# A change to a kernel

A Trainium2 kernel in raw Bass. Each change is traced through the code before it is run; then its result is given, and at the end why.

## The inputs

From the reference program:

~~~python
D_MODEL = 1024
BATCH = 1
SEQ = 256
DEPTH = 2
DEC_BATCH = 1
DEC_SEQ = 64
PAST_LEN = 256
CHUNK = 64
D_PLE = 256
N_ATT = (DEPTH + 1) // 2
N_REC = DEPTH // 2
HEAD_DIM = 64
FOX_HEADS = 8
Q_BLOCK = 128
SWA_HEADS = 8
SWA_KV_HEADS = 2
SWA_GROUP = SWA_HEADS // SWA_KV_HEADS
WINDOW = 128
WINDOW_CHUNKS = WINDOW // CHUNK
ML_HEADS = 4
ML_QK = 128
ML_V = 256
D_FF = 4096
CONV_W = 3
EPS = 1e-6
NEG = -1e30
ATT_SIZES = (FOX_HEADS * HEAD_DIM, FOX_HEADS * HEAD_DIM, FOX_HEADS * HEAD_DIM, FOX_HEADS, SWA_HEADS * HEAD_DIM, SWA_KV_HEADS * HEAD_DIM, SWA_KV_HEADS * HEAD_DIM)
REC_SIZES = (ML_HEADS * ML_QK, ML_HEADS * ML_QK, ML_HEADS * ML_V, ML_HEADS, ML_HEADS, ML_HEADS * ML_V)
ATT_IN = 3 * FOX_HEADS * HEAD_DIM + FOX_HEADS + SWA_HEADS * HEAD_DIM + 2 * SWA_KV_HEADS * HEAD_DIM
REC_IN = 2 * ML_HEADS * ML_QK + 2 * ML_HEADS * ML_V + 2 * ML_HEADS
ATT_OUT = (FOX_HEADS + SWA_HEADS) * HEAD_DIM
REC_OUT = ML_HEADS * ML_V
~~~

The reference program's inputs, by name, type and shape:

~~~text
x_prompt: float32 [1, 256, 1024]
x_sample: float32 [1, 64, 1024]
p_prompt: float32 [2, 1, 256, 256]
p_sample: float32 [2, 1, 64, 256]
cache_fox_k: float32 [1, 1, 256, 8, 64]
cache_fox_v: float32 [1, 1, 256, 8, 64]
cache_fox_logf: float32 [1, 1, 256, 8]
cache_swa_k: float32 [1, 1, 128, 2, 64]
cache_swa_v: float32 [1, 1, 128, 2, 64]
state_mlstm_c: float32 [1, 1, 4, 128, 256]
state_mlstm_n: float32 [1, 1, 4, 128]
state_mlstm_m: float32 [1, 1, 4]
state_ffn_conv: float32 [2, 1, 2, 4096]
ln_mix_pre: float32 [2, 1024]
ln_mix_post: float32 [2, 1024]
ln_ffn_pre: float32 [2, 1024]
ln_ffn_post: float32 [2, 1024]
w_att_in: float32 [1, 1024, 2312]
fox_fb: float32 [1, 8]
swa_sink: float32 [1, 8]
w_att_out: float32 [1, 1024, 1024]
w_rec_in: float32 [1, 1024, 3080]
rec_ig_b: float32 [1, 4]
rec_fg_b: float32 [1, 4]
rec_norm: float32 [1, 1024]
w_rec_out: float32 [1, 1024, 1024]
w_ffn_up: float32 [2, 1024, 8192]
ffn_conv_w: float32 [2, 3, 4096]
ffn_conv_b: float32 [2, 4096]
w_ffn_down: float32 [2, 4096, 1024]
w_ple: float32 [2, 256, 1024]
w_ple_gate: float32 [2, 1024, 1024]
~~~

## The kernel

This version passes the check below. Parts that the changes do not touch are left out, as marked.

~~~python
from contextlib import ExitStack
import concourse.bass as bass
from concourse import mybir
ACT = mybir.ActivationFunctionType
ALU = mybir.AluOpType
F32 = mybir.dt.float32
F32R = mybir.dt.float32r
X = mybir.AxisListType.X
P = 128
D = 1024
KT = D // P
TP, TS = 256, 64
T = TP + TS
FF = 4096
FT = FF // P
# ... lines 16 to 18 left out
MH, DK, DV = 4, 128, 256
EPS = 1e-6
NEG = -1e30
R = 4
# ... lines 23 to 29 left out
UNITS, at = {}, 0
for l, n_in in ((0, len(ATT_COLS)), (1, len(REC_COLS))):
    for name, n in ((f"in{l}", n_in), (f"out{l}", 8), (f"ple_a{l}", 1), (f"up{l}", 2 * FT), (f"down{l}", FT), (f"ple_b{l}", 1), (f"gate{l}", 8)):
        UNITS[name] = at
        at += n
N_UNITS = at
AHEAD = 3
# ... lines 37 to 66 left out
def group_order():
# ... lines 68 to 81 left out
    for l in range(2):
        if l:
            for e in recurrent_events():
                if e[0] == "unit":
# ... lines 86 to 97 left out
        ple = [(f"ple{l}", i) for i in range(8)]
        o += [("Cp", h) for h in range(MH)] + ple[0:4] if l else ple[0:4]
        o += [(f"up{l}", i) for i in range(2 * FT)]
        o += [(f"down{l}", i) for i in range(8)] + ple[4:8]
        o += [(f"gate{l}", i) for i in range(8)]
    return o
GROUPS = {key: n for n, key in enumerate(group_order())}
assert len(GROUPS) == len(group_order())
def group_banks():
    fixed = {("pt_e", 7): 4, ("pt_o", 7): 5, ("pt_s", 7): 6}
# ... lines 108 to 113 stand in the diff
        b = fixed.get(key)
        if b is None:
            k = int(key[0] in upper)
            b = 4 * k + turn[k] % 4
            turn[k] += 1
        banks.append(b)
        previous.append(last.get(b))
        last[b] = n
    return banks, previous
BANKS, PREVIOUS = group_banks()
NORMS = {f"{stage}{l}": 4 * l + i for l in range(2) for i, stage in enumerate(("mixpre", "mixpost", "ffnpre", "ffnpost"))}
DIRECT = 2
WHOLE = tuple(stage for stage in NORMS if not stage.startswith("ffnpost"))
ADDED = {stage: range(DIRECT + 1 if stage.startswith("ffnpre") else 1, KT if stage in WHOLE else KT - 1) for stage in NORMS}
def added(stage, n):
    return sum(len(ADDED[s]) for s in NORMS if NORMS[s] < NORMS[stage]) + n
def eights(stage, j):
    return 8 * (NORMS[stage] // 2) + j + 1
def encoder_step(nc, I, O):
    ctx = ExitStack()
    with ctx:
# ... lines 135 to 137 left out
        def sem(name):
            if name not in made:
                made[name] = ctx.enter_context(nc.semaphore(name))
            return made[name]
        ARENA = 2 * FT * T * 4
        arena = sb("arena", [P, ARENA // 4])
        nc_at = nc.alloc_sbuf_tensor_at
        base = nc.sbuf_base - ARENA
# ... lines 146 to 200 left out
        Y = scratch("Y", [P, 2, 3, DV])
# ... lines 202 to 204 left out
        G = scratch("G", [P, T])
# ... lines 206 to 211 left out
        hH = sb("hH", [P, KT, T], F32R)
        hL = sb("hL", [P, KT, T], F32R)
        mix = sb("mix", [P, KT, T])
        sqb = sb("sqb", [P, KT, T])
        raw = sb("raw", [P, R, D])
        wh = sb("wh", [P, R, D], F32R)
        wl = sb("wl", [P, R, D], F32R)
        gp = sb("gp", [P, 2, T + 4])
        cv = sb("cv", [P, 2, T + 2])
        us = sb("us", [P, 2, T])
        fb = sb("fb", [P, 2, T])
        obuf = fb
        lfz = [us[0:8, 0, :], us[0:8, 1, :], fb[0:8, 0, :]]
        zi, zf, zl, lf1 = us[0:4, 0, :], us[0:4, 1, :], fb[0:4, 0, :], fb[0:4, 1, :]
        Brow, mu = cv[0:4, 0, 0:T], cv[0:4, 1, 0:T]
        Frow = cv[:].rearrange("p s t -> p (s t)")[0:8, 0:TP + PAST + TS]
        rstd = sb("rstd", [P, T])
        PC = sb("PC", [P, 2, P])
        NC = sb("NC", [P, 2, P])
        cs = sb("cs", [P, 4, FT])
        peH = sb("peH", [P, 4, T], F32R)
        peL = sb("peL", [P, 4, T], F32R)
        wnH = sb("wnH", [P, KT, 8], F32R)
        wnL = sb("wnL", [P, KT, 8], F32R)
        wide0 = sb("wide0", [P, KT, 40], F32R)
        ple_a = sb("ple_a", [P, 2, T])
        ident = sb("ident", [P, P])
        ones = sb("ones", [P, P])
        cst = sb("cst", [P, 6])
        mark = sb("mark", [1, 1])
        ms = sb("ms", [P, 3])
        rcol = sb("rcol", [P, 3])
# ... lines 244 to 249 stand in the diff
        def gid(name, i=0):
            return GROUPS[name, i]
        def gbank(g):
            return bank[BANKS[g]]
        def done(g):
            return bank_done[BANKS[g]]
        READ = {}
        def read_by(name, signal, n, earlier=0):
            for i in range(n):
# ... lines 259 to 265 left out
        for l in range(2):
# ... lines 267 to 272 left out
            for i in range(2 * FT):
                READ[gid(f"up{l}", i)] = (("us" if i % 2 else "gp") + str(l), i // 2 + 1)
# ... lines 275 to 286 left out
        for gi in range(len(GROUPS)):
# ... lines 288 to 290 left out
        def bank_free(eng, g):
            if PREVIOUS[g] is not None:
                name, value = READ[PREVIOUS[g]]
                eng.wait_ge(sem(name), value)
        def bank_full(eng, g, it=0):
            signal, value = FULL[g]
            eng.wait_ge(signal, value + it)
        def x_added(eng, stage, j):
            eng.wait_ge(sem("x_vector"), KT * (NORMS[stage] // 2) + j + 1)
        def add_squares(eng, ops, stage, tiles=range(KT)):
            base = ADDED[stage][0] - 1
            for n, j in enumerate(ADDED[stage]):
                if j not in tiles:
                    continue
                eng.wait_ge(sem("sq"), 8 * NORMS[stage] + j + 1)
                if n:
                    eng.wait_ge(sem("sq_added"), added(stage, n))
                ops.tensor_tensor(sqb[:, base, :], sqb[:, base, :], sqb[:, j, :], ALU.add).then_inc(sem("sq_added"), 1)
# ... lines 309 to 313 left out
        def _(sp):
            def load(u):
                if u >= R:
                    sp.wait_ge(lo_ready, u - R + 1)
                sp.dma_start(raw[:, u % R, :], I["weights"][u]).then_inc(raw_landed[u % R], 16)
            def looped_loads(u0, n):
                with sp.Fori(0, n // R) as it:
                    for s in range(R):
                        u = u0 + s
                        sp.wait_ge(lo_ready, it * R + (u - R + 1))
                        src = I["weights"][bass.ds(it * R + u, 1)].rearrange("a p c -> (a p) c")
                        sp.dma_start(raw[:, u % R, :], src).then_inc(raw_landed[u % R], 16)
# ... lines 326 to 332 left out
            def first_loads():
# ... lines 334 to 337 left out
                sp.dma_start(bcol[:], I["bias"]).then_inc(sem("ld_bias"), 16)
# ... lines 339 to 365 left out
        def _(pool):
# ... lines 367 to 369 left out
            def link(ins):
                n[0] += 1
                ins.then_inc(ch, 1)
# ... lines 373 to 394 left out
            g.memset(gp[:], 0.0).then_inc(sem("const2"), 1)
# ... lines 396 to 403 left out
            for l in range(2):
                if l == 0:
                    def spread_queries(s):
                        pool.wait_ge(sem("in_read0"), 3 + s if s < 4 else 7 + 3 * (s - 4))
                        tile = 4 + s if s < 4 else s - 4
                        g.tensor_copy(QB[0:64, s, 0:64], mix[0:64, tile, TP:T]).then_inc(sem("queries"), 1)
                        g.tensor_copy(QB[64:128, s, 64:128], mix[64:128, tile, TP:T]).then_inc(sem("queries"), 1)
                    pool.wait_ge(sem("PT_zero"), 1)
                    pool.wait_ge(sem("in_read0"), 1)
                    for group in range(2):
                        for half in range(2):
                            g.tensor_copy(kdup[64 * half:64 * half + 64, group, :], kplain[64 * group:64 * group + 64, :]).then_inc(sem("keys_doubled"), 1)
# ... lines 416 to 432 left out
                else:
# ... lines 434 to 456 left out
                    for e in recurrent_events():
                        if e[0] == "W":
# ... lines 459 to 461 left out
                            g.tensor_tensor(mix[:, h, TP:T], mix[:, h, TP:T], sdec[:, h, :], ALU.mult).then_inc(sem("q_scaled"), 1)
                        elif e[0] == "Y":
                            h = e[1]
                            pool.wait_ge(sem("Yvar"), h + 1)
                            g.tensor_tensor(yf["w"][:, h % 2, :], yf["v"][:, h % 2, :], cst[:, 2:5], ALU.pow).then_inc(sem("Yroot"), 1)
# ... lines 467 to 479 left out
                def ffn_round(it):
                    for s in range(2):
                        pool.wait_ge(sem(f"gelu{l}"), it * 2 + (s + 1))
                        pool.wait_ge(sem(f"us{l}"), it * 2 + (s + 1))
# ... lines 484 to 493 left out
                pool.wait_ge(sem(f"f{l}"), FT)
# ... lines 495 to 498 left out
        def _(pe):
            mmul = nc.tensor.matmul
            trans = nc.tensor.transpose
            def block3(u, k, out, rh, rl, first, last, end):
                a, b = wh[:, u % R, k * P:(k + 1) * P], wl[:, u % R, k * P:(k + 1) * P]
                mmul(out, a, rh[:, k, :], start=first, stop=False)
                mmul(out, a, rl[:, k, :], start=False, stop=False)
                m = mmul(out, b, rh[:, k, :], start=False, stop=last)
                if end:
                    m.then_inc(unit_used, 1)
            def unit(u, out, rh, rl, first=True, last=True, hook=None, it=0, ks=range(8)):
                if 0 in ks:
                    pe.wait_ge(lo_ready, it + (u + 1))
                for k in ks:
                    if hook:
                        hook(k)
                    block3(u, k, out, rh, rl, first and k == 0, last and k == 7, k == 7)
            def ahead(us, gs, rh, rl, hi_wait, lo_wait, summed=None):
                for k in range(8):
                    hi_wait(k)
                    if summed and 2 <= k < DIRECT + 2:
                        pe.wait_ge(sem("sq"), 8 * NORMS[summed] + k - 1)
                        tile_sums(k - 2, k == 2)
                    for u, gi in zip(us, gs):
                        if k == 0:
                            bank_free(pe, gi)
                            pe.wait_ge(lo_ready, u + 1)
                        for w in (wh, wl):
                            mmul(gbank(gi)[:, 0:T], w[:, u % R, k * P:(k + 1) * P], rh[:, k, :], start=w is wh and k == 0, stop=False)
                    lo_wait(k)
                    for u, gi in zip(us, gs):
# ... lines 530 to 535 stand in the diff
                for t, c in enumerate((0, P, T - P)):
                    m = mmul(bank[4][:, t:t + 1], sqb[:, j, c:c + P], ones[:, 0:1], start=first and t == 0, stop=last, skip_group_check=True)
                if last:
                    m.then_inc(sem("sq_sum"), 1)
            def stats(stage):
                base = ADDED[stage][0] - 1
                pe.wait_ge(sem("sq_added"), added(stage, len(ADDED[stage])))
                tile_sums(base, base == 0, stage in WHOLE)
                if stage not in WHOLE:
                    pe.wait_ge(sem("sq"), 8 * NORMS[stage] + KT)
                    tile_sums(KT - 1, False, True)
# ... lines 547 to 553 stand in the diff
            pe.wait_ge(sem("const"), 1)
            pe.wait_ge(sem("const_step"), 3)
            for i in range(WARM):
                mmul(bank[7][:, 0:P], ones[:], ident[:], start=True, stop=True)
            def first_units():
                out = [gbank(gid("in0", i))[:, 0:T] for i in range(FIRST)]
                def hi_hi(i, k):
                    if k == 0:
                        bank_free(pe, gid("in0", i))
                        pe.wait_ge(hi_ready, i + 1)
                    pe.wait_ge(sem("h_hi"), k + 1)
                    mmul(out[i], wh[:, i, k * P:(k + 1) * P], hH[:, k, :], start=k == 0, stop=False)
                def lo_hi(i, k):
                    if k == 0:
                        pe.wait_ge(lo_ready, i + 1)
                    mmul(out[i], wl[:, i, k * P:(k + 1) * P], hH[:, k, :], start=False, stop=False)
                def hi_lo(i, k):
                    pe.wait_ge(sem("h_lo"), k + 1)
                    m = mmul(out[i], wh[:, i, k * P:(k + 1) * P], hL[:, k, :], start=False, stop=k == 7)
                    if k == 7:
                        m.then_inc(unit_used, 1)
# ... lines 575 to 619 left out
            def out_block(l, i, at):
                gi, u = gid(f"out{l}", i), UNITS[f"out{l}"] + i
                pe.wait_ge(sem(f"o_lo{l}"), at + 1)
                if at == 0:
                    bank_free(pe, gi)
                    pe.wait_ge(lo_ready, u + 1)
# ... lines 626 to 754 left out
            def input_recurrent():
                for e in recurrent_events():
                    name, a = e[0], e[1:]
                    if name == "unit":
                        if a[0] == 0:
                            ahead([UNITS["in1"], UNITS["in1"] + 1], [gid("in1", 0), gid("in1", 1)], hH, hL, *prenorm_waits("mixpre1"))
# ... lines 761 to 775 left out
                    elif name == "spread":
# ... lines 777 to 781 left out
                        mmul(gbank(gi)[:, 0:T], selM[:, h:h + 1].to_broadcast([P, P]), NM[:], start=True, stop=True).then_inc(done(gi), 1)
                    elif name == "W":
# ... lines 784 to 790 left out
                        mmul(b[:, 384:448], k[:, T - P:T], q[:, TP:T], start=True, stop=True).then_inc(done(gi), 1)
# ... lines 792 to 814 left out
                        pe.wait_ge(sem("P"), h + 1)
# ... lines 816 to 827 left out
                    elif name == "Cs":
# ... lines 829 to 832 left out
                        mmul(gbank(gi)[:, 0:DV + 1], Kg[:, h, 2, :], Vaug[:, h, 2, :], start=True, stop=True).then_inc(done(gi), 1)
# ... lines 834 to 842 left out
            for l in range(2):
# ... lines 844 to 854 left out
                def ple_blocks(first, end):
                    for i in range(first, end):
                        gi = gid(f"ple{l}", i)
                        bank_free(pe, gi)
                        u = UNITS[f"ple_{'ab'[i // 4]}{l}"]
                        pe.wait_ge(lo_ready, u + 1)
                        out = gbank(gi)[:, 0:T]
                        for k in range(2):
                            c = k * 512 + (i % 4) * P
                            a, b = wh[:, u % R, c:c + P], wl[:, u % R, c:c + P]
                            mmul(out, a, peH[:, 2 * l + k, :], start=k == 0, stop=False)
                            mmul(out, a, peL[:, 2 * l + k, :], start=False, stop=False)
                            m = mmul(out, b, peH[:, 2 * l + k, :], start=False, stop=k == 1)
                        m.then_inc(unit_used if i % 4 == 3 else done(gi), 1)
                if l == 1:
                    pe.wait_ge(sem("C_new"), MH)
                if l == 1:
                    prompt_state(0)
                    stats(f"mixpost{l}")
                    prompt_state(1)
                    spread_rms(f"mixpost{l}")
                    prompt_state(2)
                    prompt_state(3)
                    ple_blocks(0, 4)
                else:
                    ple_blocks(0, 1)
                    stats(f"mixpost{l}")
                    ple_blocks(1, 2)
# ... lines 883 to 896 stand in the diff
                for i in range(8):
                    gi = gid(f"down{l}", i)
                    bank_free(pe, gi)
                    for q in range(4):
                        unit(u0 + 4 * i + q, gbank(gi)[:, 0:T], FH[:, 8 * q:8 * q + 8, :], FL[:, 8 * q:8 * q + 8, :], q == 0, q == 3,
                             hook=(lambda k: pe.wait_ge(sem(f"f_lo{l}"), 8 * q + k + 1)) if i == 0 else None)
                stats(f"ffnpost{l}")
                ple_blocks(4, 5)
                spread_rms(f"ffnpost{l}")
                ple_blocks(5, 8)
                u0 = UNITS[f"gate{l}"]
                ahead(range(u0, u0 + AHEAD), [gid(f"gate{l}", i) for i in range(AHEAD)], OH, OL,
                      lambda k: pe.wait_ge(sem("xs_hi"), 8 * l + k + 1), lambda k: pe.wait_ge(sem("xs_lo"), 8 * l + k + 1))
                for i in range(AHEAD, 8):
                    gi = gid(f"gate{l}", i)
                    bank_free(pe, gi)
                    unit(u0 + i, gbank(gi)[:, 0:T], OH, OL)
        @block.scalar
        def _(act):
            A = nc.scalar.activation
            act.dma_start(NC[:], I["norms"]).then_inc(sem("ld_norms"), 16)
            def hi(u, it=None):
                if it is None:
                    if u >= N_UNITS:
                        return
                    act.wait_ge(raw_landed[u % R], 16 * (u // R + 1))
                    if u >= R:
                        act.wait_ge(unit_used, u - R + 1)
                else:
# ... lines 926 to 931 stand in the diff
            def table(function):
                A(mark[:], mark[:], function)
            def prenorm(l, j, col):
                A(hH[:, j, :], xT[:, j, :], ACT.Copy, scale=NC[:, l, col + j:col + j + 1]).then_inc(sem("h_hi"), 1)
                A(sqb[:, j, :], xT[:, j, :], ACT.Square).then_inc(sem("sq"), 1)
            def tok_copy(name, i):
                gi = gid(name, i)
                b = gbank(gi)
                bank_full(act, gi)
                dst, c = (Stok, P) if i == 0 else (Vtok, (i - 1) * P)
                A(dst[:, :, c:c + P], b[:, 0:3 * P].rearrange("p (t c) -> p t c", c=P), ACT.Copy).then_inc(sem(f"{name}_read"), 1)
            def weights(s):
                b = s % 2
                for i, (_, _, c, w) in enumerate(pieces(s)):
                    act.wait_ge(sem("s_moved"), 5 * s + i + 1)
                    A(S_sb[:, b, c:c + w], S_sb[:, b, c:c + w], ACT.Exp, scale=-1.0, bias=nmax[:, b, i:i + 1],
# ... lines 948 to 951 left out
            def pt_copy(s):
# ... lines 953 to 956 left out
                A(PTe[:], gbank(gi)[:, 0:384], ACT.Copy).then_inc(sem("pt_e"), 1)
# ... lines 958 to 961 left out
                A(PTs[TS:P, n * P:(n + 1) * P], gbank(gi)[TS:P, n * P:(n + 1) * P], ACT.Copy).then_inc(sem("pt_s"), 1)
            def o_hi(s):
                gi = gid("o", s)
                bank_full(act, gi)
                A(OH[:, K_ORDER[s], :], gbank(gi)[:, 0:T], ACT.Copy).then_inc(sem("o_hi0"), 1)
            def input_attention():
# ... lines 968 to 970 left out
                for j in range(KT):
                    act.wait_ge(sem(f"ld_x{j // 2}"), 16)
                    A(hH[:, j, :], xT[:, j, :], ACT.Copy, scale=NC[:, 0, 64 + j:65 + j]).then_inc(sem("h_hi"), 1)
# ... lines 974 to 978 left out
                for j in range(KT):
                    A(sqb[:, j, :], xT[:, j, :], ACT.Square).then_inc(sem("sq"), 1)
# ... lines 981 to 987 left out
                A(wnH[:], wnr[:, 1], ACT.Copy).then_inc(sem("narrow_hi"), 1)
                for r0 in range(0, P, 32):
                    ins = A(selR[r0:r0 + 8, :], ident[0:8, 0:8], ACT.Copy)
                ins.then_inc(sem("sel"), 1)
                act.wait_ge(sem("sel"), 1)
                A(selS[:], selR[0:40, :].bitcast(F32).unsqueeze(2).to_broadcast([40, NH, 64]), ACT.Copy).then_inc(sem("sel"), 1)
                hi(6)
                hi(7)
                for name, i in attention_events():
                    if name == "u":
                        hi(i + R)
                    elif name == "S":
                        weights(i)
                        if i == 0:
                            act.wait_ge(sem("ld_pe"), 16)
                            A(peH[:].rearrange("p a t -> p (a t)"), pef[:].rearrange("p a t -> p (a t)"), ACT.Copy).then_inc(sem("pe_hi"), 1)
                    elif name == "PT":
                        pt_copy(i)
                        if i == 1:
                            act.wait_ge(sem("lf_abs"), 1)
                            A(lfz[1], lfz[1], ACT.Exp, scale=-1.0).then_inc(sem("lf_exp"), 1)
                            act.wait_ge(sem("lf_exp"), 1)
                            A(lfz[1], lfz[1], ACT.Ln, bias=cst[0:8, 1:2]).then_inc(sem("lf_ln"), 1)
                        elif i == 2:
                            act.wait_ge(sem("Frow"), 1)
                            A(FrowR[0:8, :], Frow, ACT.Copy)
                            A(FrowR[64:72, :], Frow, ACT.Copy).then_inc(sem("Frow_hi"), 1)
                    elif name == "vt":
                        tok_copy(name, i)
                    elif name == "narrow":
                        gi = gid("narrow0", 0)
                        bank_full(act, gi)
                        A(lfz[1], gbank(gi)[32:40, 0:T], ACT.Copy).then_inc(sem("z_parts"), 1)
                    elif name == "o":
                        o_hi(i)
            def input_recurrent():
                u0 = UNITS["in1"]
                act.wait_ge(sem("M_zero"), 1)
                for i, (part, c) in enumerate(((wnH, 0), (wnH, 4), (wnL, 0), (wnL, 4))):
                    ins = A(wide[:, :, 32 * i:32 * i + 4], part[:, :, c:c + 4].bitcast(F32), ACT.Copy)
                ins.then_inc(sem("wide"), 1)
                A(selM[0:4, :], ident[0:4, 0:4], ACT.Copy)
                A(selM[32:36, :], ident[0:4, 0:4], ACT.Copy).then_inc(sem("sel_M"), 1)
                for e in recurrent_events():
# ... lines 1032 to 1034 left out
                    elif name == "unit":
                        i = a[0]
                        hi(u0 + i + R)
                        if i == 3:
                            act.wait_ge(sem("lf_abs"), 2)
                            A(zl, zl, ACT.Exp, scale=-1.0).then_inc(sem("lf_exp"), 1)
                            act.wait_ge(sem("lf_exp"), 2)
                            A(zl, zl, ACT.Ln, bias=cst[0:4, 1:2]).then_inc(sem("lf_ln"), 1)
                        elif i == 4:
                            act.wait_ge(sem("mu_ready"), 1)
                            A(NM[0:4, :], mu, ACT.Copy, scale=-1.0).then_inc(sem("mu_hi"), 1)
# ... lines 1046 to 1049 left out
                    elif name == "rows":
                        act.wait_ge(sem("rows_read"), 1)
                        A(tokG[:, 0:2, 32:36], tokG[:, 0:2, 32:36], ACT.Exp, scale=-1.0)
                        A(tokG[TS:P, 2, 32:36], tokG[TS:P, 2, 32:36], ACT.Exp, scale=-1.0).then_inc(sem("m_scales"), 1)
                    elif name == "narrow":
                        gi = gid("narrow1", 0)
                        bank_full(act, gi)
                        for part, dst in ((32, zf), (96, zl), (64, zi)):
                            ins = A(dst, gbank(gi)[part:part + 4, 0:T], ACT.Copy)
                        ins.then_inc(sem("z_parts"), 1)
                    elif name == "spread":
# ... lines 1061 to 1065 left out
                        A(sdec[:, h, :], gbank(gi)[:, TP:T], ACT.Exp, bias=m0[:, h:h + 1]).then_inc(sem("sdec"), 1)
                        for t, (c, w) in enumerate(((0, TP), (TP, P), (384, TS))):
                            rows = TURNED[t][1]
                            ins = A(Dm[rows, h, c:c + w], Dm[rows, h, c:c + w], ACT.Exp, bias=tokG[rows, t, h:h + 1])
                        ins.then_inc(sem("D"), 1)
                    elif name == "ktok":
# ... lines 1072 to 1074 left out
                        act.wait_ge(sem("D"), h + 1)
                        for t, last in enumerate((TP - 1, 383, 447)):
                            rows = TURNED[t][1]
                            ins = A(Kg[rows, h, t, :], gbank(gi)[rows, t * P:(t + 1) * P], ACT.Copy, scale=Dm[rows, h, last:last + 1])
                        ins.then_inc(sem("Kg"), 1)
                    elif name == "vtok":
# ... lines 1081 to 1083 left out
                        A(Vaug[:, h, 0:2, 0:DV], gbank(gi)[:, :].rearrange("p (t c) -> p t c", t=2), ACT.Copy).then_inc(sem("vtok_read"), 1)
                        gi = gid("vtok", 2 * h + 1)
                        bank_full(act, gi)
                        A(Vaug[TS:P, h, 2, 0:DV], gbank(gi)[TS:P, 0:DV], ACT.Copy).then_inc(sem("vtok_read"), 1)
# ... lines 1088 to 1096 left out
                    elif name == "heads":
                        for v in range(2):
                            j = 2 * a[0] + v
                            act.wait_ge(sem("mo_f"), j + 1)
                            A(OH[:, j, :], obuf[:, v, :], ACT.Copy).then_inc(sem("o_hi1"), 1)
            for l in range(2):
# ... lines 1103 to 1106 left out
                for i in range(8):
                    gi = gid(f"out{l}", i)
                    bank_full(act, gi)
                    A(sqb[:, i, :], gbank(gi)[:, 0:T], ACT.Square).then_inc(sem("sq"), 1)
                    A(mix[:, i, :], gbank(gi)[:, 0:T], ACT.Copy, scale=NC[:, l, 72 + i:73 + i]).then_inc(sem("mixed"), 1)
                    hi(UNITS[f"out{l}"] + i + R)
                    if i == 6:
                        table(ACT.Sqrt)
                root(f"mixpost{l}")
                def prompt_state(h):
                    gi = gid("Cp", h)
                    bank_full(act, gi)
                    A(Cp[:, h, :], gbank(gi)[:, 0:DV + 1], ACT.Copy).then_inc(sem("Cp"), 1)
                def ple_copy(i):
                    gi = gid(f"ple{l}", i)
                    bank_full(act, gi)
                    A(ple_a[:, i, :] if i < 2 else sqb[:, i, :], gbank(gi)[:, 0:T], ACT.Copy).then_inc(sem("ple_sb"), 1)
                if l == 1:
                    for h in range(2):
                        prompt_state(h)
                else:
                    ple_copy(0)
                    ple_copy(1)
                for j in range(KT):
                    if l == 1 and j == 1:
                        prompt_state(2)
# ... lines 1133 to 1149 stand in the diff
                    for s in range(2):
                        if s or not first:
                            hi(u0 + 2 * s + R, it)
                        act.wait_ge(sem(f"gp{l}"), it * 2 + (s + 1))
                        j = it * 2 + s
                        A(cv[:, s, :], gp[:, s, 2:T + 4], ACT.Identity, scale=PC[:, l, bass.ds(j + 64, 1)],
                          bias=PC[:, l, bass.ds(j + 96, 1)]).then_inc(sem(f"cv{l}"), 1)
                        act.wait_ge(sem(f"conv{l}"), it * 4 + (2 * s + 2))
                        A(cv[:, s, :], cv[:, s, :], ACT.Gelu_apprx_tanh).then_inc(sem(f"gelu{l}"), 1)
                        if s or not first:
                            hi(u0 + 2 * s + 1 + R, it)
                        act.wait_ge(sem(f"f{l}"), it * 2 + (s + 1))
                        A(FH[:, bass.ds(j, 1), :].rearrange("p a t -> p (a t)"), fb[:, s, :], ACT.Copy).then_inc(sem(f"f_hi{l}"), 1)
                ffn_round(0, True)
                with act.Fori(1, FT // 2) as it:
                    ffn_round(it)
                u0 = UNITS[f"down{l}"]
                for i in range(8):
                    for q in range(4):
                        if q == 3:
                            gi = gid(f"down{l}", i)
                            bank_full(act, gi)
                            A(sqb[:, i, :], gbank(gi)[:, 0:T], ACT.Square).then_inc(sem("sq"), 1)
                            A(mix[:, i, :], gbank(gi)[:, 0:T], ACT.Copy, scale=NC[:, l, 88 + i:89 + i]).then_inc(sem("ffn_mixed"), 1)
# ... lines 1174 to 1178 left out
                def x_hi(i):
                    x_added(act, f"ffnpost{l}", i)
                    A(OH[:, i, :], xT[:, i, :], ACT.Copy).then_inc(sem("xs_hi"), 1)
# ... lines 1182 to 1199 left out
                if l == 0:
                    act.wait_ge(sem("x_out0"), 8)
                    prenorm(1, 7, 64)
                    table(ACT.Sqrt)
        @block.vector
        def _(dve):
            V = nc.vector
            def lo(u, it=None):
                if it is None:
                    if u >= N_UNITS:
                        return
                    dve.wait_ge(hi_ready, u + 1)
                else:
                    dve.wait_ge(hi_ready, it * 4 + (u + 1))
                V.tensor_tensor(wl[:, u % R, :], raw[:, u % R, :], wh[:, u % R, :].bitcast(F32), ALU.subtract).then_inc(lo_ready, 1)
            def prenorm_lo(stage, l, j, col):
                dve.wait_ge(sem("h_hi"), eights(stage, j))
                V.scalar_tensor_tensor(out=hL[:, j, :], in0=xT[:, j, :], scalar=NC[:, l, col + j:col + j + 1],
                                       in1=hH[:, j, :].bitcast(F32), op0=ALU.mult, op1=ALU.subtract).then_inc(sem("h_lo"), 1)
            def inverse_root(stage):
                dve.wait_ge(sem("root"), NORMS[stage] + 1)
# ... lines 1221 to 1227 stand in the diff
                    lo(between[0])
# ... lines 1229 to 1235 stand in the diff
                        lo(between[j + 1])
                    if j >= lag:
                        low(j - lag)
                for j in range(KT - lag, KT):
                    low(j)
                lo(between[KT])
            def scaled(l, i, dst, rows=slice(0, P), factor=None, src_rows=None, last=True, name=None):
                sr = src_rows or rows
                src = gbank(gid(name or f"in{l}", i))[sr, 0:T]
                if factor is None:
                    ins = V.tensor_tensor(dst, src, rstd[sr, :], ALU.mult)
                else:
                    ins = V.scalar_tensor_tensor(out=dst, in0=src, scalar=factor, in1=rstd[sr, :], op0=ALU.mult, op1=ALU.mult)
                if last:
                    ins.then_inc(sem(f"in_read{l}"), 1)
                return ins
            def narrow_rows(z):
# ... lines 1253 to 1257 left out
                V.tensor_tensor(z[0], z[0], rstd[0:8, :], ALU.mult).then_inc(s, 1)
# ... lines 1259 to 1262 left out
                V.scalar_tensor_tensor(out=z[1], in0=z[0], scalar=-1.0, in1=z[0], op0=ALU.mult, op1=ALU.max).then_inc(sem("lf_abs"), 1)
# ... lines 1264 to 1294 left out
            def normalise(s):
# ... lines 1296 to 1303 left out
                for i, (_, _, c, w) in enumerate(pieces(s)):
                    V.tensor_scalar(S_sb[:, b, c:c + w], S_sb[:, b, c:c + w], ainv[:, b, i:i + 1], None, ALU.mult).then_inc(sem("p_ready"), 1)
# ... lines 1306 to 1315 left out
            def input_attention():
                def h_low(j):
                    dve.wait_ge(sem("h_hi"), j + 1)
                    V.scalar_tensor_tensor(out=hL[:, j, :], in0=xT[:, j, :], scalar=NC[:, 0, 64 + j:65 + j], in1=hH[:, j, :].bitcast(F32),
                                           op0=ALU.mult, op1=ALU.subtract).then_inc(sem("h_lo"), 1)
# ... lines 1321 to 1332 left out
                V.tensor_scalar(nsink5[:].rearrange("p a b -> p (a b)"), sink5[:].rearrange("p a b -> p (a b)"), -1.0, None, ALU.mult).then_inc(sem("sinks"), 1)
# ... lines 1334 to 1409 left out
            def running_rows():
# ... lines 1411 to 1416 left out
                for c, n in ((0, TP), (TP, TS)):
                    V.tensor_tensor_scan(out=Brow[:, c:c + n], data0=one.to_broadcast([4, n]), data1=lf1[:, c:c + n], initial=0.0,
                                         op0=ALU.mult, op1=ALU.add).then_inc(step, 1)
# ... lines 1420 to 1423 left out
                for c, n, first in ((0, TP, 0.0), (TP, TS, bcol[0:4, 3:4])):
                    ins = V.tensor_tensor_scan(out=mu[:, c:c + n], data0=one.to_broadcast([4, n]), data1=G[0:4, c:c + n], initial=first,
                                               op0=ALU.mult, op1=ALU.max)
                ins.then_inc(sem("mu_ready"), 1)
                dve.wait_ge(sem("mu_ready"), 1)
                V.tensor_tensor(G[32:36, :], Brow, mu, ALU.add).then_inc(sem("rows_ready"), 1)
            def input_recurrent():
                st = sem("y_step")
                ns = [0]
                def link(ins):
                    ns[0] += 1
                    ins.then_inc(st, 1)
                    dve.wait_ge(st, ns[0])
                u0 = UNITS["in1"]
# ... lines 1438 to 1444 left out
                def head_norm(h):
# ... lines 1446 to 1448 left out
                    for t in range(3):
# ... lines 1450 to 1452 left out
                        ins = V.tensor_scalar(den[rows, t:t + 1], gbank(gi)[rows, DV:DV + 1], -1.0, tokG[rows, t, 32 + h:33 + h], ALU.mult, ALU.max)
                    link(ins)
                    for t in range(3):
                        rows = TURNED[t][1]
                        ins = V.tensor_tensor(den[rows, t:t + 1], gbank(gid("Y", 3 * h + t))[rows, DV:DV + 1], den[rows, t:t + 1], ALU.max)
# ... lines 1458 to 1462 left out
                def head_scale(h):
# ... lines 1464 to 1467 left out
                    for t in range(3):
                        rows = TURNED[t][1]
                        V.tensor_scalar(Y[rows, b, t, :], gbank(gid("Y", 3 * h + t))[rows, 0:DV], f[rows, t:t + 1], None, ALU.mult).then_inc(sem("Yn"), 1)
                for e in recurrent_events():
                    name, a = e[0], e[1:]
                    if name == "unit":
# ... lines 1474 to 1485 left out
                        if i == 4:
                            dve.wait_ge(sem("mu_hi"), 1)
                            V.scalar_tensor_tensor(out=NM[32:36, :], in0=mu, scalar=-1.0, in1=NM[0:4, :].bitcast(F32),
                                                   op0=ALU.mult, op1=ALU.subtract).then_inc(sem("mu_split"), 1)
# ... lines 1490 to 1499 left out
                    elif name == "spread":
# ... lines 1501 to 1504 left out
                        V.tensor_tensor(Dm[:, h, TP:448], gbank(gi)[:, P:T], MT[:, TP:448], ALU.add).then_inc(sem("D_raw"), 1)
                    elif name == "W":
                        h = a[0]
                        gi = gid("W", h)
                        dve.wait_ge(sem("D"), h + 1)
# ... lines 1510 to 1513 left out
                        V.tensor_tensor(Pm[TS:P, h % 2, 384:448], gbank(gi)[TS:P, 384:448], Dm[TS:P, h, 384:448], ALU.mult).then_inc(sem("P"), 1)
# ... lines 1515 to 1518 left out
                    elif name == "Cs":
# ... lines 1520 to 1522 left out
                        V.scalar_tensor_tensor(out=C[:, h, :], in0=C[:, h, :], scalar=sdec[:, h, TS - 1:TS], in1=gbank(gi)[:, 0:DV + 1],
                                               op0=ALU.mult, op1=ALU.add).then_inc(sem("C_new"), 1)
                    elif name == "heads":
                        h = a[0]
                        dve.wait_ge(sem("og"), 2 * h + 2)
                        for v in range(2):
# ... lines 1529 to 1531 left out
                            V.scalar_tensor_tensor(out=obuf[:, v, :], in0=gbank(gi)[:, 0:T], scalar=NC[:, 1, 96 + j:97 + j],
                                                   in1=sig[:, j, :], op0=ALU.mult, op1=ALU.mult).then_inc(sem("mo_f"), 1)
                        for v in range(2):
                            j = 2 * h + v
                            dve.wait_ge(sem("o_hi1"), j + 1)
                            V.tensor_tensor(OL[:, j, :], obuf[:, v, :], OH[:, j, :].bitcast(F32), ALU.subtract).then_inc(sem("o_lo1"), 1)
            for l in range(2):
                if l == 0:
                    input_attention()
                else:
                    input_recurrent()
                for i in range(7):
                    lo(UNITS[f"out{l}"] + i + R)
# ... lines 1545 to 1553 stand in the diff
                def ffn_round(it, first=False):
# ... lines 1555 to 1565 stand in the diff
                            lo(u0 + 2 * s + R, it)
                        dve.wait_ge(sem(f"cv{l}"), it * 2 + (s + 1))
                        for tap in (1, 0):
                            V.scalar_tensor_tensor(out=cv[:, s, :], in0=gp[:, s, tap:tap + T + 2], scalar=PC[:, l, bass.ds(j + 32 * tap, 1)],
                                                   in1=cv[:, s, :], op0=ALU.mult, op1=ALU.add).then_inc(sem(f"conv{l}"), 1)
# ... lines 1571 to 1577 stand in the diff
                        V.tensor_tensor(FL[:, bass.ds(j, 1), :].rearrange("p a t -> p (a t)"), fb[:, s, :],
                                        FH[:, bass.ds(j, 1), :].rearrange("p a t -> p (a t)").bitcast(F32), ALU.subtract).then_inc(sem(f"f_lo{l}"), 1)
                dve.wait_ge(sem("ld_taps"), 16)
                ffn_round(0, True)
                with dve.Fori(1, FT // 2) as it:
                    ffn_round(it)
                for i in range(31):
                    lo(UNITS[f"down{l}"] + i + R)
                inverse_root(f"ffnpost{l}")
                dve.wait_ge(sem("ffn_mixed"), 8 * l + 8)
# ... lines 1588 to 1590 left out
                u = UNITS[f"gate{l}"]
                postnorm(f"ffnpost{l}", x_lo, 1, {1: u + 2, 8: u + 3})
                for i in range(8):
# ... lines 1594 to 1597 left out
                    else:
                        dve.wait_ge(sem("ple_sb"), 6 * l + (i + 1 if i < 2 else i - 1))
                        ple = ple_a[:, i, :] if i < 2 else sqb[:, i, :]
                    V.tensor_tensor(sgb[:, i % 2, :], sgb[:, i % 2, :], ple, ALU.mult).then_inc(sem("sg"), 1)
# ... lines 1602 to 1615 left out
def kernel(**inputs):
# ... lines 1617 to 1624 left out
    for l in range(2):
        w_in, cols, w_out = (a["w_att_in"], ATT_COLS, a["w_att_out"]) if l == 0 else (a["w_rec_in"], REC_COLS, a["w_rec_out"])
        up, down, ple, gate = a["w_ffn_up"][l], a["w_ffn_down"][l], a["w_ple"][l], a["w_ple_gate"][l]
# ... lines 1628 to 1635 left out
        both = np.concatenate([prompt, sample], axis=0).T
# ... lines 1637 to 1645 left out
    bias = np.zeros((8, 4), np.float32)
# ... lines 1647 to 1653 left out
        for half in range(2):
# ... lines 1655 to 1669 left out
    ins = {name: nc.dram_tensor(f"in_{name}", v.shape, F32, kind="ExternalInput").ap() for name, v in laid.items()}
# ... lines 1671 to 1689 left out
~~~

## The check

Each version is built for the chip and then run in the instruction-level simulator with its race detector on. The run must end, and the outputs must be finite and agree with the reference within bounds. A version can fail by a data race, a semaphore race, a deadlock, NaN or inf, wrong values, a read of memory that it has not written, or a refusal by the build. The simulator fills memory that was never written with NaN and refuses most reads of bytes that still belong to an earlier tile. The race detector takes semaphore waits and drains, with what follows from them, as order. Queue order serves between TensorE's matmuls and transposes, except in the row-tile case below; on another engine it does not order a compute instruction's write after an earlier compute instruction's read, whatever the distance. It also counts as data races, when nothing orders them, two engines on one PSUM bank and 32-partition quadrant, reads included; two matmuls from different row tiles of one tiling mode into one bank and quadrant; and two Pool instructions in which different Q7 cores both read or both write the same 16 partitions, the cores being counted from each operand's start partition. A wait on an engine's compute instruction covers its earlier compute instructions. Most reads of SBUF or PSUM bytes last written under another tensor's name are refused, padding included.

## Change 1, to the kernel above

~~~diff
--- before.py
+++ after.py
@@ -108,6 +108,7 @@
     fixed.update({("o", s): 7 for s in range(8)})
     fixed.update({("in0", 4): 6, ("in0", 5): 7})
     fixed.update({(f"ple{l}", i): 4 + i for l in range(2) for i in (2, 3)})
+    fixed.update({(f"up{l}", 0): 5 for l in range(2)})
     upper = ("rows", "spread", "W", "Y", "Cs")
     banks, turn, last, previous = [], [0, 0], {}, []
     for n, key in enumerate(group_order()):
@@ -244,6 +245,7 @@
         bcol = sb("bcol", [8, 4])
         sgb = us
         bank = [ctx.enter_context(nc.psum_tensor(f"bank{i}", [P, 512], F32)) for i in range(8)]
+        rms_bank = bank[4][:, P:P + T]
         raw_landed = [sem(f"raw_landed{i}") for i in range(R)]
         hi_ready, lo_ready, unit_used = sem("hi_ready"), sem("lo_ready"), sem("unit_used")
         bank_done = [sem(f"bank_done{i}") for i in range(8)]
@@ -530,6 +532,46 @@
                         m = mmul(gbank(gi)[:, 0:T], wh[:, u % R, k * P:(k + 1) * P], rl[:, k, :], start=False, stop=k == 7)
                         if k == 7:
                             m.then_inc(unit_used, 1)
+            def ahead_four(us, gs, rh, rl, hi_wait, lo_wait, lag, summed=None):
+                out = [gbank(gi)[:, 0:T] for gi in gs]
+                def high(n, k):
+                    mmul(out[n], wh[:, us[n] % R, k * P:(k + 1) * P], rh[:, k, :], start=k == 0, stop=False)
+                def low(n, k):
+                    m = mmul(out[n], wh[:, us[n] % R, k * P:(k + 1) * P], rl[:, k, :], start=False, stop=n < 2 and k == 7)
+                    if n < 2 and k == 7:
+                        m.then_inc(unit_used, 1)
+                for k in range(8):
+                    hi_wait(k)
+                    if summed and 2 <= k < DIRECT + 2:
+                        pe.wait_ge(sem("sq"), 8 * NORMS[summed] + k - 1)
+                        tile_sums(k - 2, k == 2)
+                    for n in range(2):
+                        if k == 0:
+                            bank_free(pe, gs[n])
+                            pe.wait_ge(lo_ready, us[n] + 1)
+                        high(n, k)
+                        mmul(out[n], wl[:, us[n] % R, k * P:(k + 1) * P], rh[:, k, :], start=False, stop=False)
+                    if k == 0:
+                        bank_free(pe, gs[2])
+                        pe.wait_ge(hi_ready, us[2] + 1)
+                    high(2, k)
+                    lo_wait(k)
+                    for n in range(3):
+                        low(n, k)
+                    if k >= lag:
+                        if k == lag:
+                            bank_free(pe, gs[3])
+                            pe.wait_ge(hi_ready, us[3] + 1)
+                        high(3, k - lag)
+                        low(3, k - lag)
+                for k in range(8 - lag, 8):
+                    high(3, k)
+                    low(3, k)
+            def weights_low(u, gi, rh):
+                pe.wait_ge(lo_ready, u + 1)
+                for k in range(8):
+                    m = mmul(gbank(gi)[:, 0:T], wl[:, u % R, k * P:(k + 1) * P], rh[:, k, :], start=False, stop=k == 7)
+                m.then_inc(unit_used, 1)
             def prenorm_waits(stage):
                 return [lambda k: pe.wait_ge(sem("h_hi"), eights(stage, k)), lambda k: pe.wait_ge(sem("h_lo"), eights(stage, k))]
             def tile_sums(j, first, last=False):
@@ -547,7 +589,7 @@
             def spread_rms(stage):
                 pe.wait_ge(sem("rcol"), NORMS[stage] + 1)
                 for t, (tokens, _) in enumerate(TURNED):
-                    m = trans(bank[5][:, tokens], rcol[:, t:t + 1].to_broadcast([P, P]), ident[:])
+                    m = trans(rms_bank[:, tokens], rcol[:, t:t + 1].to_broadcast([P, P]), ident[:])
                 m.then_inc(sem("rms_rows"), 1)
             def rms_at(stage, at):
                 return lambda k: spread_rms(stage) if k == at else None
@@ -883,14 +925,17 @@
                     spread_rms(f"mixpost{l}")
                     ple_blocks(2, 4)
                 u0, g0 = UNITS[f"up{l}"], gid(f"up{l}", 0)
-                ahead(range(u0, u0 + AHEAD), range(g0, g0 + AHEAD), hH, hL,
-                      *prenorm_waits(f"ffnpre{l}"), summed=f"ffnpre{l}")
+                ahead_four(range(u0, u0 + 4), range(g0, g0 + 4), hH, hL, *prenorm_waits(f"ffnpre{l}"), lag=3, summed=f"ffnpre{l}")
                 stats(f"ffnpre{l}")
-                bank_free(pe, g0 + 3)
-                unit(u0 + 3, gbank(g0 + 3)[:, 0:T], hH, hL, hook=rms_at(f"ffnpre{l}", 5))
-                with pe.Fori(1, FT // 2) as it:
+                weights_low(u0 + 2, g0 + 2, hH)
+                spread_rms(f"ffnpre{l}")
+                weights_low(u0 + 3, g0 + 3, hH)
+                for s in range(4, 8):
+                    bank_free(pe, g0 + s)
+                    unit(u0 + s, gbank(g0 + s)[:, 0:T], hH, hL)
+                with pe.Fori(2, FT // 2) as it:
                     for s in range(4):
-                        gi = g0 + s
+                        gi = g0 + 4 + s
                         pe.wait_ge(sem(("us" if s % 2 else "gp") + str(l)), it * 2 + (s // 2 - 1))
                         unit(u0 + s, gbank(gi)[:, 0:T], hH, hL, it=it * 4)
                 u0 = UNITS[f"down{l}"]
@@ -926,6 +971,14 @@
                     act.wait_ge(raw_landed[u % R], it * 16 + 16 * (u // R + 1))
                     act.wait_ge(unit_used, it * 4 + (u - R + 1))
                 A(wh[:, u % R, :], raw[:, u % R, :], ACT.Copy).then_inc(hi_ready, 1)
+            def hi_half(u, half):
+                c = slice(512 * half, 512 * half + 512)
+                if half == 0:
+                    act.wait_ge(raw_landed[u % R], 16 * (u // R + 1))
+                    act.wait_ge(unit_used, u - R + 1)
+                ins = A(wh[:, u % R, c], raw[:, u % R, c], ACT.Copy)
+                if half:
+                    ins.then_inc(hi_ready, 1)
             def root(stage):
                 act.wait_ge(sem("sq_sum"), NORMS[stage] + 1)
                 A(ms[:], bank[4][:, 0:3], ACT.Sqrt, scale=1.0 / D, bias=cst[:, 5:6]).then_inc(sem("root"), 1)
@@ -1133,17 +1186,17 @@
                         prompt_state(3)
                     if l == 1 and j in (2, 3):
                         ple_copy(j - 2)
-                    if j == 5:
-                        hi(UNITS[f"ple_a{l}"] + R)
                     x_added(act, f"mixpost{l}", j)
                     prenorm(l, j, 80)
+                    if j in (1, 2):
+                        hi_half(UNITS[f"ple_a{l}"] + R, j - 1)
                 act.wait_ge(sem("scratch_out"), l + 1)
                 u0 = UNITS[f"up{l}"]
                 def ffn_round(it, first=False):
                     if first:
                         act.wait_ge(sem("ld_taps"), 16)
+                        hi(u0 + R)
                         root(f"ffnpre{l}")
-                        hi(u0 + R)
                     table(ACT.Gelu_apprx_tanh)
                     if first:
                         hi(u0 + 1 + R)
@@ -1221,7 +1274,7 @@
                 V.reciprocal(rcol[:], ms[:]).then_inc(sem("rcol"), 1)
             def rms_rows(stage):
                 dve.wait_ge(sem("rms_rows"), NORMS[stage] + 1)
-                V.tensor_copy(rstd[:], bank[5][:, 0:T]).then_inc(sem("rstd"), 1)
+                V.tensor_copy(rstd[:], rms_bank).then_inc(sem("rstd"), 1)
                 dve.wait_ge(sem("rstd"), NORMS[stage] // 2 + 1)
             def postnorm(stage, low, lag, between):
                 if 0 in between:
@@ -1229,7 +1282,7 @@
                 dve.wait_ge(sem("rms_rows"), NORMS[stage] + 1)
                 k0 = KT * (NORMS[stage] // 2)
                 for j in range(KT):
-                    V.tensor_tensor(mix[:, j, :], mix[:, j, :], bank[5][:, 0:T], ALU.mult).then_inc(sem("post_vector"), 1)
+                    V.tensor_tensor(mix[:, j, :], mix[:, j, :], rms_bank, ALU.mult).then_inc(sem("post_vector"), 1)
                     dve.wait_ge(sem("post_vector"), k0 + j + 1)
                     V.tensor_tensor(xT[:, j, :], xT[:, j, :], mix[:, j, :], ALU.add).then_inc(sem("x_vector"), 1)
                     if j + 1 in between and j + 1 < KT:
@@ -1545,9 +1598,10 @@
                 add_squares(dve, V, f"mixpost{l}", (7,))
                 inverse_root(f"mixpost{l}")
                 dve.wait_ge(sem("mixed"), 8 * l + 8)
-                postnorm(f"mixpost{l}", lambda j: prenorm_lo(f"ffnpre{l}", l, j, 80), 1, {1: UNITS[f"out{l}"] + 7 + R, 8: UNITS[f"ple_a{l}"] + R})
+                postnorm(f"mixpost{l}", lambda j: prenorm_lo(f"ffnpre{l}", l, j, 80), 1, {8: UNITS[f"up{l}"] + 2})
+                lo(UNITS[f"up{l}"] + 3)
+                lo(UNITS[f"up{l}"] + R)
                 inverse_root(f"ffnpre{l}")
-                lo(UNITS[f"up{l}"] + R)
                 rms_rows(f"ffnpre{l}")
                 dve.wait_ge(sem("scratch_out"), l + 1)
                 u0, g0 = UNITS[f"up{l}"], gid(f"up{l}", 0)
@@ -1555,11 +1609,12 @@
                     for s in range(2):
                         j = it * 2 + s
                         ga, gu = g0 + 2 * s, g0 + 2 * s + 1
+                        gate_bank, up_bank = [gbank(g + (0 if first else 4)) for g in (ga, gu)]
                         hist = NC[:, l, 0:64].rearrange("p (r j) -> p r j", r=2)[:, :, bass.ds(j, 1)].rearrange("p r j -> p (r j)")
                         V.tensor_copy(gp[:, s, 258:260], hist)
                         bank_full(dve, ga, it * 4)
-                        V.tensor_tensor(gp[:, s, 2:258], gbank(ga)[:, 0:TP], rstd[:, 0:TP], ALU.mult)
-                        V.tensor_tensor(gp[:, s, 260:324], gbank(ga)[:, TP:T], rstd[:, TP:T], ALU.mult).then_inc(sem(f"gp{l}"), 1)
+                        V.tensor_tensor(gp[:, s, 2:258], gate_bank[:, 0:TP], rstd[:, 0:TP], ALU.mult)
+                        V.tensor_tensor(gp[:, s, 260:324], gate_bank[:, TP:T], rstd[:, TP:T], ALU.mult).then_inc(sem(f"gp{l}"), 1)
                         if first and s == 0:
                             lo(u0 + 1 + R)
                         else:
@@ -1571,7 +1626,7 @@
                             if tap:
                                 dve.wait_ge(sem(f"conv{l}"), it * 4 + (2 * s + 1))
                         bank_full(dve, gu, it * 4)
-                        V.tensor_tensor(us[:, s, :], gbank(gu)[:, 0:T], rstd[:], ALU.mult).then_inc(sem(f"us{l}"), 1)
+                        V.tensor_tensor(us[:, s, :], up_bank[:, 0:T], rstd[:], ALU.mult).then_inc(sem(f"us{l}"), 1)
                         if s or not first:
                             lo(u0 + 2 * s + 1 + R, it)
                         dve.wait_ge(sem(f"f_hi{l}"), it * 2 + (s + 1))
~~~

### Trace

1. The hunks, in order:
- `group_banks`: `("up0",0)` and `("up1",0)` are fixed to bank 5, so the 0..3 rotation has one turn fewer per layer.
- `rms_bank = bank[4][:, P:P + T]`: columns 128..447 of bank 4.
- New `ahead_four` and `weights_low`: four up units, using `wh`, `wl`, `hi_ready`, `lo_ready`, `unit_used`.
- `spread_rms` transposes into `rms_bank` instead of bank 5.
- The up phase on TensorE: `ahead_four`, stats, low parts of units 2 and 3, units 4..7, then a loop from 2 with banks of `g0 + 4 + s`.
- `hi_half`: the upper split of one weight unit in two halves. `hi(u0 + R)` moves before `root`.
- `rms_rows` and `postnorm` read `rms_bank`.
- `postnorm` for mixpost gets `{8: up+2}`, then `lo(up+3)` and `lo(up+R)`.
- The FFN round on VectorE picks `gate_bank` and `up_bank` from `g + 0` in the first round and `g + 4` later.

2. Bank numbering. Let up1 get rotating bank t. Then unit i (i >= 1) gets (t + i - 1) % 4. Unit 4+s gets (t+3+s) % 4, and units 8+s, 12+s up to 60+s give the same value. The TensorE loop with `gi = g0 + 4 + s` is therefore right for it = 2, 15 and 31, and VectorE's `g + 4` names the same banks. In the first round it uses `g0..g0+3`, where unit 0 is in bank 5. This closes.

3. Bank release in the loop: `it * 2 + (s // 2 - 1)`. At it=2, s=0, unit 8 reuses unit 4's bank. Unit 4 is gate tile 2, whose read makes gp reach 3, and 4 - 1 = 3. At s=3, unit 11 follows unit 7, up tile 3, value 4, and 4 + 0 = 4. At it=31, s=0, unit 124 of the numbering lies on unit 120's bank: gate tile 60, value 61, and 62 - 1 = 61. Units 4..7 use `bank_free`, which follows `PREVIOUS`. This closes.

4. Weight units. `ple_a = out + 8` and `up = ple_a + 1`. So `out + 7 + R = up + 2` and `ple_a + R = up + 3`. Units up+0 and up+1 are `out + 5 + R` and `out + 6 + R`, which `for i in range(7)` lowers. Then come up+2 (key 8), up+3 and up+4. The order on `lo_ready` stays sequential. ScalarE makes up+2 at i=7 of the out loop, up+3 by `hi_half`, up+4 by `hi(u0 + R)`. Both halves precede the one `hi_ready` increment on the same engine, and a wait on it covers earlier instructions. This closes.

5. Does `hi_half` at j=1 deadlock? It waits `unit_used >= ple_a + 1`, given by ple block 3. TensorE reaches that after `spread_rms(mixpost)` and before `ahead_four`. In layer 1, blocks 0 and 1 take the banks of Cp 0 and 1, which ScalarE reads before the j loop. Blocks 2 and 3 are in banks 6 and 7. Nothing there waits on j=1. In `ahead_four`, in layer 1, unit 3 takes ple0's bank; it waits at k=3, after `h_hi` of tile 3, and `ple_copy(0)` stands at j=2, before that. No cycle in the printed lines.

6. `lo(up+4)` needs `hi(u0+R)`, which waits `unit_used >= u0 + 1`, from the k=7 low matmul of unit 0. That needs `h_lo` of tile 7, issued inside `postnorm` before `lo(up+4)`. `weights_low(u0+2)` needs `lo(up+2)`, issued after the last low. The root on ScalarE follows and needs only `stats`. TensorE increments `unit_used` for units 0 and 1 at k=7, then 2, then 3, so counts map to units. This closes.

7. Accumulation flags in bank 4. `tile_sums` starts with `start=first and t == 0`, which clears the bits of the bank. The transposes write columns 128..447 only after `rcol`, which follows the `root` read of columns 0..2. The sums are finished by then, so cleared bits cost nothing. The rms values are data, and a later start clears bits, not data. The numbers survive. This closes for values.

8. Who uses bank 4 while VectorE reads `rms_bank`? In `postnorm("mixpost…")`, for j in 0..7, VectorE runs `V.tensor_tensor(mix[:, j, :], mix[:, j, :], rms_bank, ALU.mult)`, a read of bank 4 on all 128 partitions. Before the change this read was in bank 5. TensorE meanwhile runs `ahead_four(... summed="ffnpre…")`. At k=2 it waits `h_hi >= eights(ffnpre0, 2)` = 8 + 3 = 11 and `sq >= 8 * 2 + 1` = 17, then calls `tile_sums(0, True)`, which writes `bank[4][:, 0:1]`, `[:, 1:2]` and `[:, 2:3]`. At k=3 it calls `tile_sums(1, False)`.

9. Is some order present between those? TensorE at k=2 knows that ScalarE did tile 2, and through `x_added` that VectorE finished the add of j=2 (`x_vector` 3). Its `lo_wait(1)` before it gives low(1). Nothing implies the multiplications for j=3..7. In the other direction, VectorE between j=3 and j=7 waits on `post_vector` (its own) and on `h_hi` from ScalarE in `prenorm_lo`. ScalarE's waits there are `x_vector`, `unit_used` of ple_a and the bank signals of earlier groups. None is an increment that follows `tile_sums` on TensorE. `ahead_four` first increments `unit_used` at k=7. At k=3 TensorE knows the add of j=3, so j=4..7 remain unordered.

10. Does a wait elsewhere delay k=2? The bank of unit 0 is bank 5, units 1 and 2 are in 0..3, and `lo_ready` for up+0 and up+1 comes from before `postnorm`. The third unit waits only `hi_ready` of up+2, made in the out loop. So k=2 is free to run as soon as tile 2 is there, while VectorE goes on with j=3 and later. The columns are disjoint (0..2 against 128..447), but the Trainium skill's PSUM page says that a collision goes by bank and quadrant, not by address, and that disjoint columns still collide between TensorE writes and VectorE reads. The check counts it so too. This suspicion stands, in layer 0 and again in layer 1.

11. Remaining readers. For ffnpre, `rms_rows` copies bank 4 to `rstd`, and the next `tile_sums` is in `stats(ffnpost)`, long after the gates that need `rstd`. For ffnpost, the following `ahead` passes no `summed`, so no bank 4 sum is started during that `postnorm`. The ScalarE `root` read and the transposes are ordered through `root` and `rcol`. Only the mixpost window fails.

12. Weighing. Counts, banks of the loop, weight order and accumulation bits hold. The mixpost `postnorm` reads bank 4 while the direct ffnpre sums write bank 4 with no semaphore between. It is missing on every schedule and is met first in layer 0. The forecast is a data race through a PSUM bank conflict.

Verdict before the run: it fails with a data race (chance of passing: 4 in 100).

### Result

The version failed with a data race.

~~~text
PsumBankConflict: PSUM bank conflict (core 0): PE WRITE(bank4) and the earlier DVE READ(bank4) both use PSUM bank 4, partitions 0-31, and nothing orders them: the earlier instruction is DVE instruction #242 and engine PE is only synchronized with DVE instructions through #241.
Prior Instruction I-7832 : DVE TensorTensor out=[dt.float32@mix_set+960:[[2560, 128], [1, 320]]] in=[dt.float32@mix_set+960:[[2560, 128], [1, 320]], dt.float32@bank4_set+128:[[512, 128], [1, 320]]] op=AluOpType.mult  update:S[post_vector]++1
Current Instruction I-2059 :  PE Matmult wait:S[sq]>=17 out=[dt.float32@bank4_set:[[512, 128], [1, 1]]] in=[dt.float32@ones_set:[[128, 128], [1, 1]], dt.float32@sqb_set:[[2560, 128], [1, 128]]] start_tensor_calc=True stop_tensor_calc=False tile_size=(128, 128) tile_position=(0, 0) 
~~~

## Trying a fix

Step 8 found this: PE's matmul behind `sq` >= 17 is `tile_sums(0, True)` in bank 4, while DVE #242 multiplies from `rms_bank` during the mixpost `postnorm`. A repair must end bank 4 reads before tile 2; one copy into `rstd` does so and leaves bank 5 free.

~~~diff
--- before.py
+++ after.py
@@ -1282,6 +1282,11 @@
                 dve.wait_ge(sem("rms_rows"), NORMS[stage] + 1)
                 k0 = KT * (NORMS[stage] // 2)
+                rows = rms_bank
+                if stage.startswith("mixpost"):
+                    V.tensor_copy(rstd[:], rms_bank).then_inc(sem("post_rows"), 1)
+                    dve.wait_ge(sem("post_rows"), NORMS[stage] // 4 + 1)
+                    rows = rstd[:]
                 for j in range(KT):
-                    V.tensor_tensor(mix[:, j, :], mix[:, j, :], rms_bank, ALU.mult).then_inc(sem("post_vector"), 1)
+                    V.tensor_tensor(mix[:, j, :], mix[:, j, :], rows, ALU.mult).then_inc(sem("post_vector"), 1)
                     dve.wait_ge(sem("post_vector"), k0 + j + 1)
                     V.tensor_tensor(xT[:, j, :], xT[:, j, :], mix[:, j, :], ALU.add).then_inc(sem("x_vector"), 1)
~~~

The copy precedes the add of tile 2 on DVE, and `x_vector`, then `h_hi`, carry that order to PE before `tile_sums(0, True)`. The new semaphore reaches 1 and 2, matching `NORMS` 1 and 5. The next write of `rstd` follows the ffnpre sums, hence all eight multiplications. The risk is an unprinted reader of `rstd`, or a later fault that the first one hid; the printed banks and counts otherwise close. Chance of passing: 83 in 100.

The patched version passed the check.

The run confirms that one copy of `rms_bank` into `rstd` orders both mixpost windows, and that the rest of the patched version passes the check; it was not run on a chip. The patch cures the fault. It gives up the direct start of the multiplications, which now wait for the copy and `post_rows`. The try's "must end bank 4 reads before tile 2" is too strong: a TensorE wait on `post_vector` for the last multiplication, before the first direct sum, would also order the pair. The printed lines show no other place to mend.

## Why change 1 failed

The deciding rule is in the check and the Trainium skill's PSUM page: a collision goes by bank and quadrant, even at disjoint columns. Before the change the multiplications read bank 5 while the sums wrote bank 4, so the missing order between them did no harm. The page measures error 1004 and wrong reads, so a chip is harmed when the two overlap in time.

The trace in hindsight. The forecast was right, and steps 8 to 10 decided it: the k=2 sum against the multiplications from j=3.

Steps 2 and 3 are false in "it = 2, 15 and 31" and "unit 124". `FT // 2` is 16, so the last trip is 15: unit 60 on unit 56's bank, gate tile 28, value 29, and 30-1 = 29. The conclusion holds.

Step 10 is false in "waits only `hi_ready` of up+2": `bank_free(pe, gs[2])` stands before it, which in layer 1 likely waits for the read of Cp 3. That does not order the pair. Step 9's list of ScalarE waits omits `raw_landed` in `hi_half`. That load waits only for `lo_ready` of ple_a, given before `postnorm`, so its conclusion holds.

Step 11's "Only the mixpost window fails" rested on left-out layer 1 input lines. The failing run stopped in layer 0 and could not settle it. The patched version, which changes only the mixpost `postnorm` and still reads bank 4 in `rms_rows` and the ffnpost `postnorm`, passed in both layers and bears it out.

To carry over. When a value is moved into free columns of a PSUM bank, list every access to that bank by another engine that can run during the value's writes and reads, sums issued ahead included. Within one bank and quadrant each such pair needs an order; disjoint columns give no protection.
